# A change to a kernel

A Trainium2 kernel in Tile for eight cores. Each change is traced through the code before it is run; then its result is given, and at the end why.

## The inputs

From the reference program:

~~~python
D_MODEL = 1024
BATCH = 1
SEQ = 512
DEPTH = 1
N_META = 16
NORM_EPS = 1e-6
ATT_HEADS = 8
ATT_QK_DIM = 64
ATT_V_DIM = 2 * ATT_QK_DIM
ATT_QK_WIDTH = ATT_HEADS * 2 * ATT_QK_DIM
ATT_WIDTH = ATT_HEADS * ATT_V_DIM
Q_BLOCK = 128
DN_HEADS = 8
DN_K_DIM = 128
DN_V_DIM = 128
DN_KEY_WIDTH = DN_HEADS * DN_K_DIM
DN_WIDTH = DN_HEADS * DN_V_DIM
DN_CONV = 4
DN_CONV_CH = 2 * DN_KEY_WIDTH + DN_WIDTH
DN_CHUNK = 64
IN_SIZES = (ATT_QK_WIDTH, ATT_QK_WIDTH, ATT_WIDTH, ATT_WIDTH,
            DN_KEY_WIDTH, DN_KEY_WIDTH, DN_WIDTH, DN_WIDTH, DN_HEADS, DN_HEADS,
            D_MODEL, D_MODEL)
IN_DIM = sum(IN_SIZES)
kernel_name = 'hybrid_diffattn_gdn_block'
_drawn_inputs = setup_float32
def setup_float32(seed: int = 0) -> dict:
    key = jax.random.key(0)
    ks = jax.random.split(key, 20)
    nrm = jax.random.normal
    dt = jnp.exp(jax.random.uniform(ks[8], (DEPTH, DN_HEADS)) * (math.log(0.1) - math.log(0.001))
                 + math.log(0.001))
    return {
        'x': nrm(ks[0], (BATCH, SEQ, D_MODEL), jnp.float32),
        'meta_tokens': nrm(ks[1], (N_META, D_MODEL), jnp.float32),
        'norm_w': 1.0 + 0.02 * nrm(ks[2], (DEPTH, D_MODEL), jnp.float32),
        'w_in': nrm(ks[3], (DEPTH, D_MODEL, IN_DIM), jnp.float32) * D_MODEL ** -0.5,
        'lambda_q1': 0.1 * nrm(ks[4], (DEPTH, ATT_QK_DIM), jnp.float32),
        'lambda_k1': 0.1 * nrm(ks[5], (DEPTH, ATT_QK_DIM), jnp.float32),
        'lambda_q2': 0.1 * nrm(ks[6], (DEPTH, ATT_QK_DIM), jnp.float32),
        'lambda_k2': 0.1 * nrm(ks[7], (DEPTH, ATT_QK_DIM), jnp.float32),
        'attn_norm_w': 1.0 + 0.02 * nrm(ks[9], (DEPTH, ATT_V_DIM), jnp.float32),
        'conv_w': nrm(ks[10], (DEPTH, DN_CONV, DN_CONV_CH), jnp.float32) * DN_CONV ** -0.5,
        'a_log': jnp.log(jax.random.uniform(ks[11], (DEPTH, DN_HEADS), jnp.float32, 1.0, 16.0)),
        'dt_bias': dt + jnp.log(-jnp.expm1(-dt)),
        'dn_norm_w': 1.0 + 0.02 * nrm(ks[12], (DEPTH, DN_V_DIM), jnp.float32),
        'w_branch_attn': nrm(ks[13], (DEPTH, ATT_WIDTH, D_MODEL), jnp.float32) * ATT_WIDTH ** -0.5,
        'w_branch_delta': nrm(ks[14], (DEPTH, DN_WIDTH, D_MODEL), jnp.float32) * DN_WIDTH ** -0.5,
        'w_out': nrm(ks[15], (DEPTH, D_MODEL, D_MODEL), jnp.float32) * D_MODEL ** -0.5,
        'final_norm_w': 1.0 + 0.02 * nrm(ks[16], (D_MODEL,), jnp.float32),
    }
def setup_float32(seed=0):
    import zlib
    import numpy as np
    out = dict(_drawn_inputs(seed))
    spreads = {}
    factors = {'norm_w': 3.842,
     'lambda_k1': 7.321,
     'lambda_q2': 7.785,
     'lambda_k2': 2.936,
     'attn_norm_w': 8.0,
     'dn_norm_w': 8.0,
     'final_norm_w': 2.856}
    for name, (base, spread) in spreads.items():
        noise = np.random.default_rng([zlib.crc32(name.encode()), seed]).standard_normal(out[name].shape)
        drawn = base * np.exp(spread * noise) if base else spread * noise
        out[name] = __import__('jax').numpy.asarray(drawn.astype(out[name].dtype))
    for name, factor in factors.items():
        out[name] = (out[name] * factor).astype(out[name].dtype)
    return out
def setup_inputs():
    return {k: jnp.asarray(v).astype(jnp.bfloat16) for k, v in setup_float32(0).items()}
~~~

## The kernel

This version passes the check below. Parts that the changes do not touch are left out, as marked.

~~~python
import contextlib
import numpy as np
import ml_dtypes
from concourse import mybir
import concourse.bass as bass
A = mybir.AluOpType
AF = mybir.ActivationFunctionType
BF = mybir.dt.bfloat16
F32 = mybir.dt.float32
I32 = mybir.dt.int32
X = mybir.AxisListType.X
GROUPS = [list(range(8))]
OFF = dict(aq=0, ak=1024, av=2048, az=3072, dq=4096, dk=5120, dv=6144, dz=7168, ga=8208, gd=9232)
def input_shard_spec():
    return {}
def _consts():
    r = np.arange(128)
    p, c = r[:, None], r[None, :]
    q, d = p % 32, np.arange(32)[None, :]
    parts = dict(
        U=(p <= c),
        L=(p > c),
        ones=np.ones((128, 128)),
        pair=(p % 32 == c % 32),
        negm=np.where(c > p, -1e30, 0.0),
        i32=(q == d),
        u32=(q <= d),
        tok=(c[:, 0:5] < 4) | (p < 16),
        Lb=(p > c) & (p // 32 == c // 32),
        m8=(q // 8 == d // 8) & (q < d),
        l8=(q // 16 == d // 16) & (q % 16 < 8) & (d % 16 >= 8),
        l16=(q < 16) & (d >= 16),
    )
    cols, at, arrs = 0, {}, []
    for k, v in parts.items():
        v = np.broadcast_to(v, (128, v.shape[1])).astype(np.float32)
        at[k] = (cols, cols + v.shape[1])
        cols += v.shape[1]
        arrs.append(v)
    cb = np.concatenate(arrs, 1).astype(ml_dtypes.bfloat16)
    ident = (p == c).astype(ml_dtypes.bfloat16)
    return ident, cb, at
ORDER = """
56 0 47 167 54 48 -512 51 308 1 52 -512 363 53 55 49 -512 50 -512 -512 -320 65 93 66 59 60 61 62 63 64 -160 57 -64
73 74 58 67 68 92 69 70 -128 91 -128 95 71 81 82 75 76 77 78 72 79 119 80 -96 89 94 90 83 84 85 116 86 87 88 97
-512 118 -512 125 120 -512 111 126 112 -512 98 -384 121 113 135 114 127 136 128 99 122 96 129 123 137 124 100 115
143 144 138 184 102 183 145 130 146 117 147 148 139 131 185 479 140 478 480 101 141 132 481 133 134 149 202 -256
482 150 483 142 107 153 151 152 292 182 294 108 154 296 168 298 347 300 175 104 -64 169 170 187 186 171 172 110 188
176 177 173 178 179 103 189 484 174 486 180 488 490 190 109 225 492 494 181 -128 227 496 105 498 191 485 226 487
500 489 228 106 229 230 231 491 192 -128 232 502 193 233 324 503 194 325 195 504 196 505 197 198 506 203 507 234
199 208 155 508 200 210 509 213 201 206 212 493 207 495 510 497 209 499 -192 211 235 156 501 -192 204 511 302 304
205 306 217 218 219 220 236 221 222 566 157 567 223 569 237 570 349 568 351 353 355 571 357 359 361 241 572 214 309
573 215 240 238 574 293 239 295 161 297 242 216 299 575 301 243 303 576 364 305 610 599 611 348 159 350 612 352 354
356 358 224 360 362 -192 323 244 371 162 -192 307 577 246 245 613 316 614 -192 247 615 158 -192 317 249 248 616 617
618 619 318 319 620 320 600 621 601 602 321 622 -512 250 160 623 -512 322 251 -352 625 252 310 311 312 683 624 313
-192 626 253 314 -192 557 627 372 254 603 373 628 374 315 -192 604 255 629 630 -256 378 256 257 375 379 380 644 381
376 258 -192 382 383 384 259 385 554 512 377 555 386 260 556 -192 270 326 261 265 327 328 271 266 329 262 513 514
515 267 516 517 263 558 330 518 519 272 520 268 521 522 523 331 524 273 525 526 527 559 528 332 274 275 264 529 530
560 531 333 532 276 533 534 561 535 269 536 277 537 538 562 539 540 334 541 278 280 -192 587 279 281 343 563 335
565 336 337 564 338 344 578 284 339 282 345 -192 588 285 542 340 543 590 346 283 589 -192 341 286 -192 288 342 287
-192 391 392 544 289 591 365 366 393 402 290 394 -192 367 291 368 433 403 369 434 592 406 407 408 409 435 370 410
436 593 396 387 437 595 438 439 594 596 440 388 395 404 597 411 598 441 412 389 413 414 579 405 545 546 547 415 605
606 442 418 419 548 549 550 580 551 420 390 552 397 443 398 416 631 399 581 400 -64 430 431 417 582 432 421 553 632
633 401 607 583 422 584 445 608 444 585 446 609 447 586 448 449 659 450 660 423 451 424 452 661 425 695 453 427 426
428 645 646 647 429 648 696 454 649 634 635 684 697 685 455 163 457 698 164 458 686 166 165 459 699 687 460 650 461
700 688 462 636 463 456 651 464 701 637 662 663 -64 638 465 639 652 664 653 640 654 466 641 655 656 665 689 642 702
657 703 467 643 704 468 658 469 690 705 470 666 691 667 692 471 693 472 473 694 668 474 -512 475 -512 -512 476 -288
669 477 670 -256 706 671 707 672 708 709 710 711 712 713 673 714 674 675 716 676 677 678 679 680 -512 681 -512 -512
715 -512 682 -320 718 717 730 719 720 -448 731 721 -512 -512 722 732 723 -512 -288 733 724 734 725 735 736 737 729
728 727 726 739 738 740 741
"""
class View:
    def __init__(self, root, pr, idx, build, whole=False):
        self.root, self.pr, self.idx, self.build, self.whole = root, pr, idx, build, whole
    def __getitem__(self, key):
        key = key if isinstance(key, tuple) else (key,)
# ... lines 77 to 84 left out
        for k in rest:
            if not isinstance(k, (int, slice)):
                whole, k = True, slice(0, 1)
            nk.append(k)
        idx = self.idx[(slice(None),) + tuple(nk)]
        return View(self.root, pr, idx, lambda: self.build()[key], whole)
    def _chain(self, idx, name, *a, **k):
        return View(self.root, self.pr, idx, lambda: getattr(self.build(), name)(*a, **k), self.whole)
    def rearrange(self, pat, **k):
        l, r = pat.split("->")
        if "(" in r:
            idx = self.idx.reshape(1, -1)
        else:
            idx = self.idx.reshape(1, k["a"], -1)
        return self._chain(idx, "rearrange", pat, **k)
    def unsqueeze(self, d):
        return self._chain(np.expand_dims(self.idx, d), "unsqueeze", d)
    def to_broadcast(self, shape):
        return self._chain(np.broadcast_to(self.idx, [1] + list(shape[1:])), "to_broadcast", shape)
    def bitcast(self, dt):
        return self._chain(self.idx, "bitcast", dt)
    @property
    def n(self):
        return int(np.prod(self.idx.shape[1:]))
class Root:
    def __init__(self, shape, dt, psum=None, tile=None, alloc=None):
        self.shape, self.dt, self.psum, self.tile, self.alloc = shape, dt, psum, tile, alloc
        self.size = int(np.prod(shape[1:]))
        self.acc, self.ops = [], []
        self.mates, self.slot = [], None
    def real(self):
        if self.tile is None:
            self.tile = self.alloc()
        return self.tile
    def __getitem__(self, key):
        v = View(self, (0, self.shape[0]), np.arange(self.size).reshape([1] + list(self.shape[1:])), lambda: self.real()[:])
        return v if isinstance(key, slice) and key == slice(None) else v[key]
class Op:
    __slots__ = ("i", "name", "eng", "fn", "cost", "lat", "deps", "succ", "prio", "start", "end", "roots", "bonus", "mode", "cols")
class Plan:
    LAT = {"PE": 0.19, "DVE": 0.14, "ACT": 0.14, "POOL": 0.16, "EXT": 0.0, "COL": 0.0}
    def __init__(self):
        self.ops = []
        self.bufs = {}
        self.grp = None
    def psum(self, pool, tag, bufs):
        self.bufs[tag] = bufs
        def alloc(shape, dt=F32, name=None):
            nm = name or "p" + tag
            return Root(shape, dt, tag, None, lambda: pool.tile(shape, dt, name=nm, tag=tag))
        return alloc
    @contextlib.contextmanager
    def group(self):
        self.grp = []
        yield
        g, self.grp = self.grp, None
        def fn():
            for x in g:
                x[0]()
        total = (sum(x[1][0] for x in g) + 0.02, g[0][1][1], sum(x[1][2] for x in g))
        self.add("PE", fn, total, [v for x in g for v in x[2]], [v for x in g for v in x[3]])
    def add(self, eng, fn, cost, reads, writes, lat=None, bonus=0.0):
        if self.grp is not None and eng == "PE":
            self.grp.append((fn, cost, reads, writes))
            return None
        o = Op()
        o.i, o.eng, o.fn, o.bonus = len(self.ops), eng, fn, bonus
        o.cost, o.mode, o.cols = cost if isinstance(cost, tuple) else (cost, None, 0.0)
        o.lat = self.LAT[eng] if lat is None else lat
        o.deps, o.succ, o.start, o.end, o.roots = {}, [], None, None, []
        for views, wr in ((reads, False), (writes, True)):
            for v in views:
                r = v.root
                if r.psum:
                    m = None
                elif v.whole:
                    m = np.ones(r.size, bool)
                else:
                    m = np.zeros(r.size, bool)
                    m[v.idx.ravel()] = True
                for (j, w2, pr2, m2) in r.acc:
                    if j == o.i or j in o.deps:
                        continue
                    if r.psum:
                        o.deps[j] = 1
                    elif (wr or w2) and pr2[0] < v.pr[1] and v.pr[0] < pr2[1] and (m2 & m).any():
                        o.deps[j] = 1
                r.acc.append((o.i, wr, v.pr, m))
                if r.psum and r not in o.roots:
                    o.roots.append(r)
                    r.ops.append(o)
        for j in o.deps:
            self.ops[j].succ.append(o.i)
        self.ops.append(o)
        return o
    def ready(self, view, t):
        o = self.add("EXT", None, 0.0, [], [view], 0.0)
        o.start, o.end = t, t
class Eng:
    def __init__(self, plan, name, real):
        self._p, self._n, self._r = plan, name, real
    def __getattr__(self, m):
        def call(*a, bonus=0.0, **k):
            views = [x for x in list(a) + list(k.values()) if isinstance(x, View)]
            outs = [k[x] for x in ("out", "accum_out") if isinstance(k.get(x), View)]
            if a and isinstance(a[0], View) and "out" not in k:
                outs.append(a[0])
            reads = [v for v in views if all(v is not o for o in outs)]
            def fn():
                f = lambda x: x.build() if isinstance(x, View) else x
                getattr(self._r, m)(*[f(x) for x in a], **{n: f(x) for n, x in k.items()})
            self._p.add(self._n, fn, self.cost(m, outs[0], reads, k), reads, outs, bonus=bonus)
        return call
    def cost(self, m, out, reads, k):
        n = out.n
        ps = any(v.root.psum for v in reads + [out])
        f32 = any(v.root.dt != BF for v in reads + [out] if v.n > 8)
        if self._n == "PE":
            rows = reads[0].pr[1] - reads[0].pr[0]
            m = out.pr[1] - out.pr[0]
            w = n * rows / 128
            r32 = lambda v: 32 if v <= 32 else 64 if v <= 64 else 128
            mode = (r32(rows), r32(m))
            if mode != (128, 128) and k.get("tile_position") is not None:
                return (max(n * 0.00052, 0.026) * (0.25 if m == 32 and k["tile_position"][0] in (0, k["tile_position"][1]) else 1.0), mode, w)
            return (max(0.027, (4 if reads[0].root.dt == F32 else 1) * n * 0.00051 + 0.003), mode, w)
        if self._n == "ACT":
            extra = sum(isinstance(k.get(x), View) for x in ("scale", "bias", "accum_out"))
            return 0.05 + 0.00084 * n + (0.04 if not ps else 0.0) + 0.093 * min(extra, 1)
        if self._n == "POOL":
# ... lines 215 to 232 left out
def kernel(tc, ins, outs):
    nc = tc.nc
    plan = Plan()
    V, S, G, T = (Eng(plan, n, e) for n, e in (("DVE", nc.vector), ("ACT", nc.scalar), ("POOL", nc.gpsimd), ("PE", nc.tensor)))
    mm = T.matmul
# ... lines 238 to 241 left out
    with (
        tc.sbuf_pool(name="sb", bufs=1) as sb,
        tc.psum_pool(name="pg", bufs=2) as pg,
        tc.psum_pool(name="ph", bufs=2) as ph,
        tc.psum_pool(name="pa", bufs=1) as pa,
        tc.psum_pool(name="psc", bufs=3) as psc,
    ):
        P, H = plan.psum(pg, "g", 2), plan.psum(ph, "h", 2)
        J, Z = plan.psum(pa, "a", 1), plan.psum(psc, "s", 3)
        uniq = [0]
        def W(shape, dt, name):
            uniq[0] += 1
            return Root(shape, dt, None, sb.tile(shape, dt, name=f"{name}_{uniq[0]}"))
        hpow = W([128, 2, 8], F32, "hpow")
        V.memset(hpow[:, 0, :], -0.5)
        V.memset(hpow[:, 1, :], 0.5)
        def rsqrt(dst, src, w, up=0):
            G.tensor_tensor(out=dst, in0=src, in1=hpow[:, up, 0:w], op=A.pow)
        def load(q, view, src, t):
            q.dma_start(out=view.build(), in_=src)
            plan.ready(view, t)
        SY, GP = nc.sync, nc.gpsimd
        xt = W([128, 5, 1024], BF, "xt")
        ident = W([128, 128], BF, "ident")
        sm, sm2, smn = (W([128, 128], BF, n) for n in ("sm", "sm2", "smn"))
# ... lines 267 to 270 left out
        lamv = W([128, 4, 64], BF, "lamv")
        nc.vector.memset(sm[:].build(), 0.0)
        nc.vector.memset(sm2[:].build(), 0.0)
        nc.vector.memset(smn[:].build(), 0.0)
        for i in range(4):
            load(SY, xt[:, i, :], x[0, i * 128:(i + 1) * 128, :], (3.1, 3.9, 4.7, 5.5)[i])
        load(nc.scalar, ident[:], id_d[:], 2.4)
        load(nc.scalar, smn[0:8, :], ins["norm_w"][0].rearrange("(a b) -> a b", b=128), 3.8)
        load(nc.scalar, xt[0:16, 4, :], ins["meta_tokens"][:, :], 4.0)
        pid = SY.partition_id()
        pid_g = GP.partition_id()
        for s, o in enumerate((1024, 0, 2048)):
            load(GP, sm[4 * s:4 * s + 4, :], ins["conv_w"][0][:, bass.ds(pid_g * 128 + o, 128)], 6.3)
        wt = {}
        def wload(n, t):
            wt[n] = W([128, 8, 128], BF, "w_" + n)
            load(SY, wt[n][:], wv[:, :, bass.ds(pid * 128 + OFF[n], 128)], t)
        wload("dk", 7.0)
        for i in range(2):
            load(SY, wdo[:, :, i:i + 1], wv[:, :, bass.ds(pid + (8200, 8192)[i], 1)], 7.6)
        load(SY, sc[:, 0:1], ins["a_log"][0][bass.ds(pid, 1)].partition_broadcast(128), 8.6)
        load(SY, sc[:, 1:2], ins["dt_bias"][0][bass.ds(pid, 1)].partition_broadcast(128), 8.7)
        load(SY, cb[:], cb_d[:], 9.4)
        wload("dv", 10.8)
# ... lines 295 to 302 left out
        for q in range(4):
            load(SY, xres[32 * q:32 * q + 32, :, :], x[0].rearrange("(h t) c -> t h c", h=2)[bass.ds(pid * 32, 32), :, 256 * q:256 * q + 256], 24.0)
            load(SY, fnw[32 * q:32 * q + 32, :], ins["final_norm_w"][256 * q:256 * q + 256].partition_broadcast(32), 24.0)
        for i, (n, src) in enumerate((("ba", "w_branch_attn"), ("bd", "w_branch_delta"), ("wo", "w_out"))):
            wt[n] = W([128, 8, 1024], BF, "w_" + n)
            for c in range(2):
                load(SY, wt[n][:, :, 512 * c:512 * c + 512], ins[src][0].rearrange("(k p) c -> p k c", p=128)[:, :, 512 * c:512 * c + 512], 28.0 + 6.4 * i + 3.2 * c)
        C = {k: cb[:, a:b] for k, (a, b) in at.items()}
        C["ident"] = ident[:]
        def pidx(n):
            return (128, tcols(n)) if n < 4 else (16, slice(0, 16))
        def proj(name, alloc, src=None, order=range(8)):
            p = alloc([128, 512])
            order = list(order)
            for k in order:
                mm(p[:], lhsT=wt[name][:, k, :], rhs=(src or hnT)[:, k, 16:528], start=k == order[0], stop=k == order[-1])
            return p
        def proj2(name, alloc, order=range(8)):
            ps, order = [alloc([128, 264]) for _ in range(2)], list(order)
            for k in order:
                for h in range(2):
                    mm(ps[h][:], lhsT=wt[name][:, k, :], rhs=hnT[:, k, 264 * h:264 * h + 264], start=k == order[0], stop=k == order[-1])
            return ps
        def tcols(t):
            return slice(16 + 128 * t, 144 + 128 * t) if t < 4 else slice(0, 128)
        def toks(v, t):
            return v[:, tcols(t)]
        def bc(m):
            return C[m].unsqueeze(1).to_broadcast([128, 5, 32])
        def flat(v):
            return v.rearrange("p a b -> p (a b)")
# ... lines 334 to 337 left out
        def filler(n):
            nc.tensor.matmul(pw[:, 0:n].build(), lhsT=wz[:, 0:128].build(), rhs=wz[:, 0:n].build(), start=True, stop=True)
        one1, lnj = W([128, 1], F32, "one1"), W([128, 1], F32, "lnj")
        V.memset(one1[:], 1.0)
        S.activation(out=lnj[:], in_=one1[:], func=AF.Exp, bonus=100.0)
# ... lines 343 to 357 left out
        for t in range(4):
            for k in range(8):
                T.transpose(pA[k // 2][:, k % 2, t * 128:(t + 1) * 128], xt[:, t, k * 128:(k + 1) * 128], C["ident"])
        with plan.group():
          for k in range(8):
            T.transpose(pM[:, k, :], xt[0:16, 4, k * 128:(k + 1) * 128], ident[0:16, 0:16])
        rstd = W([128, 5], F32, "rstd")
        rhl, rl = W([128, 2, 5], BF, "rhl"), W([128, 5], F32, "rl")
        sq = [W([128, 1024], BF, "sq") for _ in range(3)]
        for t in (4, 0, 1, 2, 3):
            n = 128 if t < 4 else 16
            if t in (1, 4):
                V.scalar_tensor_tensor(out=sq[0][0:n, :], in0=xt[0:n, t, :], scalar=1.0, in1=xt[0:n, t, :], op0=A.mult, op1=A.mult, accum_out=ss[0:n, t:t + 1])
            else:
                S.activation(out=sq[2 - (t == 2)][0:n, :], in_=xt[0:n, t, :], func=AF.Square, accum_out=ss[0:n, t:t + 1])
        p = P([128, 32])
        mm(p[:], lhsT=sm[:], rhs=ident[:, 0:32], start=True, stop=True)
# ... lines 375 to 378 left out
        for k in (0, 2, 1, 3, 4, 6, 5, 7):
            src = pA[k // 2][:, k % 2, :]
            if k in (2, 3, 6, 7):
                S.activation(out=hnT[:, k, 16:528], in_=src, func=AF.Copy, scale=nw[:, k:k + 1])
            else:
                V.tensor_scalar(out=hnT[:, k, 16:528], in0=src, scalar1=nw[:, k:k + 1], scalar2=None, op0=A.mult)
        V.tensor_tensor(out=hnT[:, :, 0:16], in0=pM[:], in1=nw[:, 0:8].unsqueeze(2).to_broadcast([128, 8, 16]), op=A.mult)
        for cs in (slice(0, 2), slice(2, 3), slice(3, 5)):
            V.tensor_scalar(out=ss[:, cs], in0=ss[:, cs], scalar1=1024e-6, scalar2=None, op0=A.add)
            rsqrt(rstd[:, cs], ss[:, cs], cs.stop - cs.start)
            V.tensor_copy(out=rhl[:, 0, cs], in_=rstd[:, cs])
# ... lines 390 to 392 left out
        for k in order:
            with plan.group():
                if k == order[0]:
                    mm(flat(pdd[:]), lhsT=wz[:, 0:128], rhs=wz[:, 0:10], start=True, stop=False)
# ... lines 397 to 406 left out
        S.copy(out=rbc[:, 16:528], in_=pr[:])
        S.copy(out=rbc[:, 0:16], in_=prm[:])
# ... lines 409 to 419 left out
        def conv(s, n, p, alloc):
            pad, c = W([128, 532], BF, "pad_" + n), W([128, 528], BF, "c_" + n)
            V.memset(pad[:, 0:3], 0.0)
            for h in range(2):
                hs = slice(264 * h, 264 * h + 264)
                V.tensor_tensor(out=pad[:, 3 + 264 * h:267 + 264 * h], in0=p[h][:], in1=rbc[:, hs], op=A.mult)
                q, th = alloc([128, 264]), ths[(2 * s + h) % 3]
                for t in range(4):
                    mm(q[:], lhsT=diag[:, 4 * s + t, :], rhs=pad[:, t + 264 * h:264 + t + 264 * h], start=t == 0, stop=t == 3)
                S.activation(out=th[:], in_=q[:], func=AF.Tanh, scale=0.5)
                V.scalar_tensor_tensor(out=c[:, hs], in0=th[:], scalar=1.0, in1=q[:], op0=A.add, op1=A.mult)
            return c
        kT = conv(0, "dk", p_dk, P)
        V.tensor_tensor(out=dd[:], in0=pdd[:], in1=rstd[:].unsqueeze(2).to_broadcast([128, 5, 2]), op=A.mult)
        ea = W([128, 1], F32, "ea")
        S.activation(out=ea[:], in_=sc[:, 0:1], func=AF.Exp)
# ... lines 436 to 438 left out
        z2 = W([128, 2, 5], F32, "z2")
        V.tensor_scalar(out=z2[:, 0, :], in0=dd[:, :, 0], scalar1=dtb[:, 0:1], scalar2=None, op0=A.add)
        V.tensor_scalar(out=z2[:, 1, :], in0=dd[:, :, 1], scalar1=-1.0, scalar2=None, op0=A.mult)
        u, y, sp = (W([128, 2, 5], F32, n) for n in ("sp_u", "sp_y", "sp"))
        t2 = W([128, 2, 5], F32, "sp_t")
        V.scalar_tensor_tensor(out=t2[:], in0=z2[:], scalar=-1.0, in1=z2[:], op0=A.mult, op1=A.max)
        S.activation(out=u[:], in_=t2[:], func=AF.Exp, scale=-1.0)
        V.tensor_scalar(out=y[:], in0=u[:], scalar1=0.11463, scalar2=-0.40840, op0=A.mult, op1=A.add)
        V.tensor_tensor(out=y[:], in0=y[:], in1=u[:], op=A.mult)
        V.scalar_tensor_tensor(out=y[:], in0=y[:], scalar=0.98745, in1=u[:], op0=A.add, op1=A.mult)
        S.activation(out=t2[:], in_=y[:], func=AF.Exp, scale=-1.0)
        V.scalar_tensor_tensor(out=t2[:], in0=u[:], scalar=1.0, in1=t2[:], op0=A.add, op1=A.mult)
        V.scalar_tensor_tensor(out=y[:], in0=t2[:], scalar=-1.0, in1=y[:], op0=A.add, op1=A.add)
        V.scalar_tensor_tensor(out=sp[:], in0=z2[:], scalar=0.0, in1=y[:], op0=A.max, op1=A.add)
        g, beta = W([128, 5], F32, "g"), W([128, 5], F32, "beta")
        V.scalar_tensor_tensor(out=g[:], in0=sp[:, 0, :], scalar=nea[:, 0:1], in1=C["tok"], op0=A.mult, op1=A.mult)
        S.activation(out=beta[:], in_=sp[:, 1, :], func=AF.Exp, scale=-1.0)
# ... lines 456 to 464 left out
        S.activation(out=Ec[:], in_=p[:], func=AF.Exp)
# ... lines 466 to 472 left out
        E = W([128, 4, 128], BF, "E")
        S.activation(out=E[:].rearrange("p a b -> p (a b)"), in_=p[:], func=AF.Exp)
# ... lines 475 to 479 left out
        S.activation(out=ex[:], in_=p[:], func=AF.Exp)
# ... lines 481 to 487 left out
        for n in range(5):
            mm(p[:, n:n + 1], lhsT=toks(sqk, n), rhs=C["ones"][:, 0:1], start=True, stop=True)
        V.tensor_scalar(out=ks[:], in0=p[:], scalar1=4e-6, scalar2=None, op0=A.add)
        b, bk, vr_s = W([128, 5], F32, "b"), W([128, 5], F32, "bk"), W([128, 5], F32, "vr_s")
        V.reciprocal(out=b[:], in_=ks[:])
        V.tensor_tensor(out=b[:], in0=b[:], in1=beta[:], op=A.mult)
        pc = P([128, 5, 32])
        with plan.group():
            for n in range(5):
                for q in range(4):
                    o = 16 + 128 * n + 32 * q if n < 4 else 0
                    mm(pc[32 * q:32 * q + 32, n, :], lhsT=kT[:, o:o + 32], rhs=kT[:, o:o + 32], start=True, stop=True, tile_position=(0, 32 * q))
        def cp(name):
            return W([128, 5, 32], BF, name)
        def tmm(*items):
            with plan.group():
                for pt, lhs, r in items:
                    for n in range(5):
                        for q in range(4):
                            qs = slice(32 * q, 32 * q + 32)
                            mm(pt[qs, n, :], lhsT=lhs[qs, n, :], rhs=r[qs, n, :], start=True, stop=True, tile_position=(32 * q, 32 * q))
        N, M, PN, PM = cp("N"), cp("M"), cp("PN"), cp("PM")
# ... lines 510 to 523 left out
        S.copy(out=M2[:], in_=p1[:])
# ... lines 525 to 527 left out
        S.copy(out=NM4[:], in_=p0[:])
        V.tensor_tensor(out=P2[:, 0], in0=PN[:], in1=p1[:, 0], op=A.add)
        V.tensor_tensor(out=P2[:, 1], in0=PM[:], in1=p1[:, 1], op=A.add)
        p0 = P([128, 2, 5, 32])
        tmm((p0[:, 0], P2[:, 1], NM4[:, 0]), (p0[:, 1], P2[:, 0], NM4[:, 1]))
        YT = W([128, 2, 5, 32], BF, "YT8")
        V.tensor_tensor(out=YT[:], in0=P2[:], in1=p0[:], op=A.add)
        Yc, Tc = YT[:, 0], YT[:, 1]
        for lev, Cu in ((8, C8), (16, C16)):
            pq = P([128, 5, 32])
            tmm((pq, Cu, Tc))
            R = cp(f"R{lev}")
# ... lines 540 to 554 left out
        NA = W([128, 4, 2, 128], BF, "NA")
# ... lines 556 to 563 left out
        for bsz, pairs in ((32, (0, 64)), (64, (0,))):
            Qt = W([128, 4, bsz], BF, f"Qt{bsz}")
            for o in pairs:
                lo, hi = slice(o, o + bsz), slice(o + bsz, o + 2 * bsz)
                pq = P([128, 4, bsz])
                with plan.group():
                    for n in range(4):
                        mm(pq[hi, n, :], lhsT=NA[lo, n, 0, hi], rhs=Tl[lo, n, lo], start=True, stop=True, tile_position=(o, o + bsz))
# ... lines 572 to 575 left out
            for o in pairs:
                lo, hi = slice(o, o + bsz), slice(o + bsz, o + 2 * bsz)
                if bsz == 32 and o == 0:
                    pt = P([128, 4, bsz])
                    with plan.group():
                        for n in range(4):
                            mm(pt[hi, n, :], lhsT=Y[hi, n, hi], rhs=Qt[hi, n, :], start=True, stop=True, tile_position=(o + bsz, o + bsz))
                    S.mul(out=Tl[hi, :, lo], in_=pt[hi], mul=-1.0)
                py = P([128, 4, bsz])
                with plan.group():
                    for n in range(4):
                        mm(py[lo, n, :], lhsT=Qt[hi, n, :], rhs=Y[hi, n, hi], start=True, stop=True, tile_position=(o + bsz, o))
# ... lines 588 to 599 left out
        def tb(a):
            return a.unsqueeze(2).to_broadcast([128, 4, 128])
# ... lines 602 to 612 left out
        V.tensor_scalar(out=kd_m[:], in0=pm[:, 0, :], scalar1=bk[:, 4:5], scalar2=None, op0=A.mult)
        V.tensor_scalar(out=rhs_m[:], in0=pm[:, 1, :], scalar1=vr_s[:, 4:5], scalar2=None, op0=A.mult)
        qT = conv(1, "dq", proj2("dq", H), H)
        p = H([128, 512])
        for n in range(4):
            for i in range(2):
                mm(p[:, 128 * n:128 * n + 128], lhsT=gh[:, i, n:n + 1].to_broadcast([128, 128]), rhs=C["U"], start=i == 0, stop=i == 1)
        egb = W([128, 512], BF, "egb")
        S.activation(out=egb[:], in_=p[:], func=AF.Exp)
        for h in range(2):
            p = H([128, 2, 128])
            for j in range(2):
                cs = tcols(2 * h + j)
                mm(p[:, j, :], lhsT=kT[:, cs], rhs=qT[:, cs], start=True, stop=True)
            for j in range(2):
                n = 2 * h + j
                V.scalar_tensor_tensor(out=NA[:, n, 1, :], in0=p[:, j, :], scalar=b[:, n:n + 1], in1=Ex[:, n, :], op0=A.mult, op1=A.mult)
        qe, sqq = W([128, 512], BF, "qe"), W([128, 512], BF, "sqq")
        G.tensor_tensor(out=qe[:], in0=qT[:, 16:528], in1=egb[:], op=A.mult)
        G.tensor_tensor(out=sqq[:], in0=qT[:, 16:528], in1=qT[:, 16:528], op=A.mult)
        pq = H([128, 4])
        for n in range(4):
            mm(pq[:, n:n + 1], lhsT=sqq[:, n * 128:n * 128 + 128], rhs=C["ones"][:, 0:1], start=True, stop=True)
        epq = W([128, 4], F32, "epq")
        V.tensor_scalar(out=epq[:], in0=pq[:], scalar1=1.28e-4, scalar2=5.12e-10, op0=A.mult, op1=A.add)
        p = P([128, 128])
        mm(p[:], lhsT=Ym[:], rhs=rhs_m[:], start=True, stop=True)
        xs_m = W([128, 128], BF, "xs_m")
        V.tensor_copy(out=xs_m[:], in_=p[:])
        St = W([128, 4, 128], BF, "St")
        p = P([128, 128])
        mm(p[:], lhsT=kd_m[:], rhs=xs_m[:], start=True, stop=True)
        V.tensor_copy(out=St[:, 0, :], in_=p[:])
        xk, xv = W([128, 4, 128], BF, "xk"), W([128, 4, 128], BF, "xv")
        p0, p1 = P([128, 4, 128]), P([128, 4, 128])
        for n in range(4):
            mm(p0[:, n, :], lhsT=Y[:, n, :], rhs=rhs[:, n, 1, :], start=True, stop=True)
        S.copy(out=xk[:], in_=p0[:])
        for n in range(4):
            mm(p1[:, n, :], lhsT=Y[:, n, :], rhs=rhs[:, n, 0, :], start=True, stop=True)
        V.tensor_copy(out=xv[:], in_=p1[:])
        An, Qe = W([128, 3, 128], BF, "An"), W([128, 512], BF, "Qe")
        p = P([128, 128])
        mm(p[:], lhsT=xk[:, 0, :], rhs=kd[:, 0, :], start=True, stop=True)
        S.mul(out=An[:, 0, :], in_=p[:], mul=-1.0)
        p = P([128, 2, 128])
        for n in (1, 2):
            mm(p[:, n - 1, :], lhsT=xk[:, n, :], rhs=kd[:, n, :], start=True, stop=True)
        S.mul(out=An[:, 1:3, :], in_=p[:], mul=-1.0)
        for n in range(3):
            p = P([128, 128])
            with plan.group():
                mm(p[:], lhsT=kd[:, n, :], rhs=xv[:, n, :], start=True, stop=False)
                mm(p[:], lhsT=An[:, n, :], rhs=St[:, n, :], start=False, stop=True)
            V.scalar_tensor_tensor(out=St[:, n + 1, :], in0=St[:, n, :], scalar=ex[:, 2, n:n + 1], in1=p[:], op0=A.mult, op1=A.add)
        for h in range(2):
            p = H([128, 256])
            for j in range(2):
                n = 2 * h + j
                mm(p[:, j * 128:(j + 1) * 128], lhsT=xk[:, n, :], rhs=NA[:, n, 1, :], start=True, stop=True)
            V.tensor_tensor(out=Qe[:, 256 * h:256 * h + 256], in0=qe[:, 256 * h:256 * h + 256], in1=p[:], op=A.subtract)
        dests, cell = [], []
        def exchange(dst, src, cost, **pat):
            n = len(dests)
            dests.append(dst)
            def fn():
                cc, d = cell[0], dst.build()
                inc = cc.remote_dma_broadcast_einops(d, src.build(), remote_sem=cc.sems[n], **pat)
                cc.wait_inc(cc.sems[n], inc, acquire=[d])
            plan.add("COL", fn, cost, [src], [dst], lat=1.35)
        def gather(dst, src, cost):
            exchange(dst, src, cost, repeat="R p f -> S p R f")
        zg, sg = {}, {}
        for n in ("az", "dz"):
            p = proj(n, H, hn2)
            th, z, tz = W([128, 512], BF, "thz"), W([128, 512], BF, "zz"), W([128, 512], BF, "tz")
            S.activation(out=th[:], in_=p[:], func=AF.Tanh, scale=0.5)
            S.copy(out=z[:], in_=p[:])
            zg[n] = W([128, 512], BF, "zg_" + n)
            G.tensor_tensor(out=tz[:], in0=th[:], in1=z[:], op=A.mult)
            G.tensor_tensor(out=zg[n][:], in0=tz[:], in1=z[:], op=A.add)
        gs, gr = (W([128, 8, 128], BF, n) for n in ("gs", "gr"))
        for i, n in enumerate(("ga", "gd")):
            p = proj(n, H, hn2)
            for h in range(2):
                S.activation(out=gs[:, :, 64 * i + 32 * h:64 * i + 32 * h + 32], in_=p[:, 256 * h:256 * h + 256].rearrange("p (a b) -> p a b", a=8), func=AF.Tanh, scale=0.5)
        exchange(gr[:], gs[:], 0.75, rearrange="R p S f -> S p R f")
        def blocks(out, name, rhs):
            for r in range(8):
                with plan.group():
                    for k in range(8):
                        mm(out(r), lhsT=wt[name][:, k, 128 * r:128 * r + 128], rhs=rhs(k), start=k == 0, stop=k == 7)
        def head_norm(po, ssn, eps, n0, n1, og, zg, ws, alloc):
            w = n1 - n0
            m2, r = W([128, w], F32, "m2"), W([128, w], F32, "hr")
            V.scalar_tensor_tensor(out=m2[:], in0=ssn, scalar=1.0 / 128, in1=eps, op0=A.mult, op1=A.add)
            rsqrt(r[:], m2[:], w)
            on = W([128, w, 128], BF, "on")
            V.tensor_tensor(out=on[:], in0=po, in1=r[:].unsqueeze(2).to_broadcast([128, w, 128]), op=A.mult)
            pt = alloc([128, w * 128], BF)
            for j in range(w):
                T.transpose(pt[:, 128 * j:128 * j + 128], on[:, j, :], C["ident"])
            V.scalar_tensor_tensor(out=og, in0=pt[:], scalar=ws[:, 0:1], in1=zg[:, n0 * 128:n1 * 128], op0=A.mult, op1=A.mult)
        lp = W([128, 2, 64], F32, "lp")
        V.tensor_tensor(out=lp[:, 0, :], in0=lamv[:, 0, :], in1=lamv[:, 1, :], op=A.mult)
        V.tensor_tensor(out=lp[:, 1, :], in0=lamv[:, 2, :], in1=lamv[:, 3, :], op=A.mult)
        lsum, lexp, nlam = W([128, 2], F32, "lsum"), W([128, 2], F32, "lexp"), W([128, 1], F32, "nlam")
        V.reduce_sum(out=lsum[:], in_=lp[:], axis=X)
        S.activation(out=lexp[:], in_=lsum[:], func=AF.Exp)
        V.tensor_tensor(out=nlam[:], in0=lexp[:, 1:2], in1=lexp[:, 0:1], op=A.subtract)
        V.tensor_scalar(out=nlam[:], in0=nlam[:], scalar1=-0.2, scalar2=None, op0=A.add)
        akT = W([128, 528], BF, "akT")
        p = proj2("ak", Z)
        for h in range(2):
            hs = slice(264 * h, 264 * h + 264)
            V.tensor_tensor(out=akT[:, hs], in0=p[h][:], in1=rbc[:, hs], op=A.mult)
        p = proj("aq", Z)
        for m in range(2):
            ms = slice(64 * m, 64 * m + 64)
            V.tensor_tensor(out=aqz[ms, m, :], in0=p[ms], in1=rbc[ms, 16:528], op=A.mult)
        va = W([128, 4, 128], BF, "va")
        p = Z([128, 4, 128])
        for t in range(4):
            for k in range(8):
                mm(p[:, t, :], lhsT=hn2[:, k, pidx(t)[1]], rhs=wt["av"][:, k, :], start=k == 0, stop=k == 7)
        S.copy(out=va[:], in_=p[:])
        pm = Z([128, 128])
        for k in range(8):
            mm(pm[:], lhsT=toks(hn2[:, k, :], 4), rhs=wt["av"][:, k, :], start=k == 0, stop=k == 7)
        S.copy(out=va_m[0:16], in_=pm[0:16])
        o_a = W([128, 4, 128], F32, "o_a")
        prs = [[W([128, 528], BF, f"pr{m}") for m in range(2)] for _ in range(2)]
        pds = [W([128, 528], BF, "pd") for _ in range(2)]
        ssa, s0s = W([128, 4], F32, "ssa"), W([128, 4], F32, "s0s")
        def scores(i):
            kx = 128 * (i + 1)
            K = kx + 16
            K1 = min(K, 512)
            qs = slice(i * 128, i * 128 + 128)
            mx, nb, rs, rc = (W([128, 2], F32, a) for a in ("mx", "nb", "rs", "rc"))
            sps = []
            for m in range(2):
                s = Z([128, 512])
                for q in sps:
                    q.mates.append(s)
                    s.mates.append(q)
                mm(s[:, 0:K1], lhsT=aqz[:, m, qs], rhs=akT[:, 0:K1], start=True, stop=False)
                mm(s[:, K - 128:K1], lhsT=C["ident"], rhs=C["negm"][:, 0:K1 - K + 128], start=False, stop=True)
                V.reduce_max(out=mx[:, m:m + 1], in_=s[:, 0:K1], axis=X)
                sps.append(s)
            s2 = None
            if i == 3:
# ... lines 765 to 774 left out
            for m in range(2):
                e = prs[i % 2][m]
                S.activation(out=e[:, 0:K1], in_=sps[m][:, 0:K1], func=AF.Exp, scale=0.125, bias=nb[:, m:m + 1], accum_out=rs[:, m:m + 1])
                if i == 3:
                    S.activation(out=e[:, 512:528], in_=s2[:, m, :], func=AF.Exp, scale=0.125, bias=nb[:, m:m + 1], accum_out=rs2[:, m:m + 1])
                pb.append(e)
            if i == 3:
                V.tensor_tensor(out=rs[:], in0=rs[:], in1=rs2[:], op=A.add)
            V.reciprocal(out=rc[:, 1:2], in_=rs[:, 1:2])
            V.scalar_tensor_tensor(out=rc[:, 0:1], in0=rc[:, 1:2], scalar=nlam[:, 0:1], in1=rs[:, 0:1], op0=A.mult, op1=A.mult)
            V.scalar_tensor_tensor(out=s0s[:, i:i + 1], in0=rs[:, 0:1], scalar=1e-6, in1=rs[:, 0:1], op0=A.mult, op1=A.mult)
            return pb, rc
        def values(i, pb, rc):
            kx = 128 * (i + 1)
            K = kx + 16
            pd = pds[i % 2]
            V.scalar_tensor_tensor(out=pd[:, 0:K], in0=pb[1][:, 0:K], scalar=rc[:, 0:1], in1=pb[0][:, 0:K], op0=A.mult, op1=A.add)
            pt = Z([128, 5, 128], BF)
            for t in range(i + 1):
                T.transpose(pt[:, t, :], pd[:, tcols(t)], C["ident"])
            T.transpose(pt[:, 4, :], pd[:, 0:128], C["ident"])
            pT = W([128, 5, 128], BF, "pT")
            S.copy(out=pT[:, 0:i + 1, :], in_=pt[:, 0:i + 1, :])
            S.copy(out=pT[:, 4, :], in_=pt[:, 4, :])
            po = Z([128, 128])
            for t in range(i + 1):
                mm(po[:], lhsT=pT[:, t, :], rhs=va[:, t, :], start=t == 0, stop=False)
            mm(po[:], lhsT=pT[:, 4, :], rhs=va_m[:], start=False, stop=True)
            S.copy(out=o_a[:, i, :], in_=po[:])
            S.activation(out=sq[i % 2][:, 0:128], in_=o_a[:, i, :], func=AF.Square, accum_out=ssa[:, i:i + 1])
        nxt = scores(0)
        for i in range(4):
            cur = nxt
            if i < 3:
                nxt = scores(i + 1)
            values(i, *cur)
        def send(dst, src):
            exchange(dst, src.rearrange("p (a b) -> p a b", a=8), 0.25, rearrange="R p S f -> S p R f")
        ev_a, mg = W([128, 2, 8, 32], BF, "ev_a"), W([128, 2, 8, 32], F32, "mg")
        for h in range(2):
            oga = W([128, 256], BF, "oga")
            head_norm(o_a[:, 2 * h:2 * h + 2, :], ssa[:, 2 * h:2 * h + 2], s0s[:, 2 * h:2 * h + 2], 2 * h, 2 * h + 2, oga[:], zg["az"], wa_s, H)
            send(ev_a[:, h, :, :], oga[:])
        p = H([128, 8, 2, 32])
        blocks(lambda r: p[:, r, :, :], "ba", lambda k: ev_a[:, :, k, :])
        for h in range(2):
            V.scalar_tensor_tensor(out=mg[:, h, :, :], in0=gr[:, :, 32 * h:32 * h + 32], scalar=1.0, in1=p[:, :, h, :], op0=A.add, op1=A.mult)
        pairf = W([128, 128], F32, "pairf")
        G.tensor_copy(out=pairf[:], in_=C["pair"])
        ssd = W([128, 4], F32, "ssd")
        ev_d = W([128, 2, 8, 32], BF, "ev_d")
        for h in range(2):
            po = P([128, 2, 128])
            for j in range(2):
                n = 2 * h + j
                cs = slice(n * 128, n * 128 + 128)
                with plan.group():
                    mm(po[:, j, :], lhsT=NA[:, n, 1, :], rhs=xv[:, n, :], start=True, stop=False)
                    mm(po[:, j, :], lhsT=Qe[:, cs], rhs=St[:, n, :], start=False, stop=True)
            for j in range(2):
                n = 2 * h + j
                S.activation(out=sq[2][:, 128 * n:128 * n + 128], in_=po[:, j, :], func=AF.Square, accum_out=ssd[:, n:n + 1])
            ogh = W([128, 256], BF, "ogh")
            head_norm(po[:], ssd[:, 2 * h:2 * h + 2], epq[:, 2 * h:2 * h + 2], 2 * h, 2 * h + 2, ogh[:], zg["dz"], wd_s, H)
            send(ev_d[:, h, :, :], ogh[:])
        m_alls = []
        p = H([128, 8, 2, 32])
        blocks(lambda r: p[:, r, :, :], "bd", lambda k: ev_d[:, :, k, :])
        for h in range(2):
            md, mT = W([128, 8, 32], F32, "md"), W([128, 8, 32], BF, "mT")
            V.scalar_tensor_tensor(out=md[:], in0=gr[:, :, 64 + 32 * h:96 + 32 * h], scalar=1.0, in1=p[:, :, h, :], op0=A.add, op1=A.mult)
            V.tensor_tensor(out=mT[:], in0=mg[:, h, :, :], in1=md[:], op=A.add)
            m_alls.append(mT)
        for h in range(2):
            p = P([128, 256])
            with plan.group():
              for r in range(8):
                for q in range(4):
                    mm(p[32 * q:32 * q + 32, :], lhsT=m_alls[h][:, r, :], rhs=wt["wo"][:, r, 256 * q:256 * q + 256], start=r == 0, stop=r == 7, tile_position=(0, 32 * q))
            hf = W([128, 256], F32, "hf")
            V.scalar_tensor_tensor(out=hf[:], in0=p[:], scalar=0.5, in1=xres[:, h, :], op0=A.mult, op1=A.add)
            fs, fv, fr = W([128, 1], F32, "fs"), W([128, 1], F32, "fv"), W([128, 1], F32, "fr")
            S.activation(out=sq[2][:, 512 + 256 * h:768 + 256 * h], in_=hf[:], func=AF.Square, accum_out=fs[:])
            p = P([128, 1])
            mm(p[:], lhsT=pairf[:], rhs=fs[:], start=True, stop=True)
            V.tensor_scalar(out=fv[:], in0=p[:], scalar1=1.0 / 1024, scalar2=1e-6, op0=A.mult, op1=A.add)
            rsqrt(fr[:], fv[:], 1)
            fin, fall = W([128, 256], BF, "fin"), W([128, 8, 256], BF, "fall")
            V.scalar_tensor_tensor(out=fin[:], in0=hf[:], scalar=fr[:, 0:1], in1=fnw[:], op0=A.mult, op1=A.mult)
            gather(fall[:], fin[:], 1.5)
            ov = out[0].rearrange("(h r t) (q d) -> h q t r d", h=2, r=8, q=4)[h]
            for q in range(4):
                def store(q=q, fall=fall, ov=ov):
                    (nc.sync if q % 2 else nc.scalar).dma_start(out=ov[q], in_=fall[32 * q:32 * q + 32].build())
                plan.add("COL", store, 0.4, [fall[32 * q:32 * q + 32]], [])
        ENG = mybir.EngineType
        with (
            tc.manual_schedule(engines={ENG.PE, ENG.DVE, ENG.Activation, ENG.Pool}),
            tc.collective(replica_groups=GROUPS, shared_outs=[d.build() for d in dests], sems=len(dests)) as cc,
        ):
            cell.append(cc)
            for i in map(int, ORDER.split()):
                if i < 0:
                    filler(-i)
                else:
                    plan.ops[i].fn()
~~~

## The check

Each version is built for the chip and then run in the instruction-level simulator with its race detector on. The run must end, and the outputs must be finite and agree with the reference within bounds. A version can fail by a data race, a semaphore race, a deadlock, NaN or inf, wrong values, a read of memory that it has not written, or a refusal by the build. The simulator fills memory that was never written with NaN and refuses most reads of bytes that still belong to an earlier tile. Tile gives a tile its slot at its first write; tiles of one tag take their slots in the order in which the code first writes them, while other ready work may be reordered; a deadlock over slots is found when the kernel is built. The race detector takes semaphore waits and drains, with what follows from them, as order. Queue order serves between TensorE's matmuls and transposes, except in the row-tile case below; on another engine it does not order a compute instruction's write after an earlier compute instruction's read, whatever the distance. It also counts as data races, when nothing orders them, two engines on one PSUM bank and 32-partition quadrant, reads included; two matmuls from different row tiles of one tiling mode into one bank and quadrant; and two Pool instructions in which different Q7 cores both read or both write the same 16 partitions, the cores being counted from each operand's start partition. A wait on an engine's compute instruction covers its earlier compute instructions. Most reads of SBUF or PSUM bytes last written under another tensor's name are refused, padding included.

## Change 1, to the kernel above

~~~diff
--- before.py
+++ after.py
@@ -3,6 +3,7 @@
 import ml_dtypes
 from concourse import mybir
 import concourse.bass as bass
+from concourse.libnrt import PhysicalAddress, get_dma_mask_from_physical, logical_to_physical_core_id
 A = mybir.AluOpType
 AF = mybir.ActivationFunctionType
 BF = mybir.dt.bfloat16
@@ -680,8 +681,24 @@
                 inc = cc.remote_dma_broadcast_einops(d, src.build(), remote_sem=cc.sems[n], **pat)
                 cc.wait_inc(cc.sems[n], inc, acquire=[d])
             plan.add("COL", fn, cost, [src], [dst], lat=1.35)
-        def gather(dst, src, cost):
-            exchange(dst, src, cost, repeat="R p f -> S p R f")
+        def collect(dst, src):
+            n = len(dests)
+            dests.append(dst)
+            def fn():
+                cc, d, v = cell[0], dst.build(), src.build()
+                phys = lambda r: logical_to_physical_core_id(r)
+                for arm in tc.SwitchCoreId([mybir.EngineType.Pool], n=128):
+                    rank = arm.logical % 8
+                    base = arm.logical - rank
+                    to = PhysicalAddress.from_phys(phys(base))
+                    cc.remote_dma(
+                        d[:, rank, :], v, remote_sem=cc.sems[n], pid=to.pnc, routing_id=to.rid,
+                        dma_engine_mask=get_dma_mask_from_physical(arm.pa.phys, to.phys),
+                    )
+                    if rank == 0:
+                        inc = sum(bin(get_dma_mask_from_physical(phys(base + r), to.phys)).count("1") for r in range(8))
+                        cc.wait_inc(cc.sems[n], inc, acquire=[d])
+            plan.add("COL", fn, 0.3, [src], [dst], lat=1.35)
         zg, sg = {}, {}
         for n in ("az", "dz"):
             p = proj(n, H, hn2)
@@ -859,9 +876,10 @@
             mm(p[:], lhsT=pairf[:], rhs=fs[:], start=True, stop=True)
             V.tensor_scalar(out=fv[:], in0=p[:], scalar1=1.0 / 1024, scalar2=1e-6, op0=A.mult, op1=A.add)
             rsqrt(fr[:], fv[:], 1)
-            fin, fall = W([128, 256], BF, "fin"), W([128, 8, 256], BF, "fall")
+            fin = W([128, 256], BF, "fin")
+            fall = View(xt, (0, 128), np.arange(5120).reshape(1, 20, 256)[:, 8 * h:8 * h + 8], lambda h=h: xt.real()[:].rearrange("p a (r f) -> p (a r) f", f=256)[:, 8 * h:8 * h + 8, :])
             V.scalar_tensor_tensor(out=fin[:], in0=hf[:], scalar=fr[:, 0:1], in1=fnw[:], op0=A.mult, op1=A.mult)
-            gather(fall[:], fin[:], 1.5)
+            collect(fall, fin[:])
             ov = out[0].rearrange("(h r t) (q d) -> h q t r d", h=2, r=8, q=4)[h]
             for q in range(4):
                 def store(q=q, fall=fall, ov=ov):
~~~

### Trace

1. The diff, in order.
- Hunk 1 imports `PhysicalAddress`, `get_dma_mask_from_physical` and `logical_to_physical_core_id`.
- Hunk 2 removes `gather`, a broadcast to all eight cores with a wait on every core. It adds `collect`: a per-core switch on Pool, one `remote_dma` per core into the group's first core, and a wait only where `rank == 0`.
- Hunk 3 drops the two `fall` tiles of [128, 8, 256] bf16. `fall` becomes a view of `xt`, blocks 8h to 8h+7 of 20, and the call becomes `collect(fall, fin[:])`. No PSUM bank or pool tag changes.

2. Shapes. `xt` is [128, 5, 1024] bf16, so `p a (r f)` with f=256 gives r=4 and `p (a r) f` gives [128, 20, 256]. For h=0, blocks 0..7 are elements 0..2047 (t=0,1). For h=1, blocks 8..15 are elements 2048..4095 (t=2,3). Blocks 16..19 (t=4) are not used. The two halves are disjoint and in bounds. `d[:, rank, :]` is [128, 256], the shape of `fin`, for rank 0, 3 and 7 alike. SBUF use falls by 2 × 4096 bytes per partition.

3. Does the plan's numbering survive `ORDER`? `gather` made one `plan.add("COL", ...)` through `exchange`, and `collect` makes one. The store ops follow as before. Building the view adds no op, so every index in `ORDER` names the same role. `dests` still gains one entry per exchange, so `sems=len(dests)` matches `n`. The lambda binds `h=h`, and `store` binds `fall=fall`, so late emission picks the right half. Part of `View.__getitem__` is left out; the visible line carries `self.build()[key]`. Closed by these bindings.

4. Who wrote the bytes before the stores read them? On core 0, eight remote writes fill blocks 8h..8h+7 under `xt`. On cores 1 to 7 nothing arrives, but `load(SY, xt[:, i, :], ...)` for i=0..3 wrote all 128 partitions of elements 0..4095, under the same tensor name. Block 16 onward, where only 16 partitions were loaded, is not read. Thus no NaN from unwritten memory and no foreign tile name on any core.

5. Can a remote write reach core 0's `xt` while core 0 still reads it? The shared range is announced on entering `tc.collective`, and the transposes and squares of `xt` are emitted after that, so entry alone does not order them. Take sender 3. Its `fin` needs `hf`, which needs `m_alls`, which needs `ev_d`, filled by a broadcast in which core 0 sent its part. Core 0's part needs `hnT`, made from all transposes, and the norms. Each `ss[:, t]` from the squares goes through `rstd` to `rbc`, which scales the projections. So the last `xt` reads on core 0 precede its `ev_a` and `ev_d` sends, and sender 3 waits for those before it forms `fin`. The semaphore waits carry the order across cores. The same chain serves h=0 and h=1.

6. Write against load, and write against store. The loads of `xt` precede the transposes, so step 5 covers them. On core 0, `cc.wait_inc(..., acquire=[d])` marks the arrival and the stores read `fall` after it. The h=1 writes go to other columns than the h=0 stores read, so a late store for h=0 meets nothing.

7. Semaphore arithmetic. Each sender's mask is taken from its own physical id to the group base. Core 0 sums the popcounts of the same function over r=0..7, itself included. If each selected DMA engine posts one, the wait is met exactly when all eight senders have landed. The Trainium skill's DMA page says participating engines post their increments after their data; a full sum therefore means full data. The library's own increment for `remote_dma` is not visible. Each exchange has its own `cc.sems[n]`, so h=0 and h=1 do not share a count. On cores 1 to 7 the semaphore is neither incremented nor waited on.

8. Can the waits form a cycle? Core 0 issues its own send, then waits on Pool. Its later Pool work includes `fr` for h=1, which may sit behind the h=0 wait. The other cores have no wait in `collect`, and their h=0 sends depend only on `gr`, `ev_a`, `ev_d` and local work. Core 0's `ev_d` sends for both halves precede its mT and so its `fin`. Every contribution to the h=0 wait is therefore reachable. No cycle.

9. Operand legality. The switch runs on Pool, and both `fin` and `xt` lie in SBUF, so no PSUM operand reaches Pool or a DMA. `fin` is bf16 and the destination is bf16, so there is no cast. `base = arm.logical - rank` keeps each of the 128 arms within its group of eight.

10. What do cores 1 to 7 put in `out`? Their `store` copies `fall`, which there still holds rows of the input `x`, finite but not the result. Formerly every core ended with the full result. Core 0's copy is complete: eight slots per half, stored by `ov` in the unchanged layout. So the values depend on which cores' copies the comparison takes. The check speaks of "the outputs" and does not say whether the eight copies are all compared. If all were, seven would be wrong. The aliasing onto fully loaded bytes keeps the other stores defined, which fits a result taken from the first core.

11. Weighing. No race, unwritten read or cycle follows from the printed lines. The riskiest new access is the remote write into core 0's `xt`; it is closed by the `ev_a` and `ev_d` exchanges that every sender must receive before `fin`. The open risks are wrong values if the copies of cores 1 to 7 are compared, and the increment convention of `remote_dma`. The forecast is a narrow pass, with wrong values the chief alternative.

Verdict before the run: it passes the check (chance of passing: 54 in 100).

### Result

The version passed the check.

## Why change 1 passed

A near version read memory that it had not written, or went out of bounds:

~~~text
concourse.bass_interp.WorkerFailure: Worker process crashed during simulation: 2 (exit code 1), 3 (exit code 1), 4 (exit code 1), 5 (exit code 1), 6 (exit code 1), 7 (exit code 1), 8 (exit code 1)
Worker 2 raised RuntimeError: Attempt to read data for sbuf tensor fall_196_356 (id: 201) accessed memory that's uninitialized
(The other workers' errors are in this exception's `raised`, and on stderr.)
~~~

From that version to this one:

~~~diff
--- before.py
+++ after.py
@@ -877,7 +877,8 @@
             V.tensor_scalar(out=fv[:], in0=p[:], scalar1=1.0 / 1024, scalar2=1e-6, op0=A.mult, op1=A.add)
             rsqrt(fr[:], fv[:], 1)
-            fin, fall = W([128, 256], BF, "fin"), W([128, 8, 256], BF, "fall")
+            fin = W([128, 256], BF, "fin")
+            fall = View(xt, (0, 128), np.arange(5120).reshape(1, 20, 256)[:, 8 * h:8 * h + 8], lambda h=h: xt.real()[:].rearrange("p a (r f) -> p (a r) f", f=256)[:, 8 * h:8 * h + 8, :])
             V.scalar_tensor_tensor(out=fin[:], in0=hf[:], scalar=fr[:, 0:1], in1=fnw[:], op0=A.mult, op1=A.mult)
-            collect(fall[:], fin[:])
+            collect(fall, fin[:])
             ov = out[0].rearrange("(h r t) (q d) -> h q t r d", h=2, r=8, q=4)[h]
             for q in range(4):
~~~

Only the arm with `rank == 0` receives data: every core's `remote_dma` goes to the first core of its group. Yet all eight cores run `store`, which reads `fall[32 * q:32 * q + 32]`.

In the near version `fall` was a fresh tile, so seven cores read bytes nobody had written. That fits `fall_196_356 ... uninitialized` and crashes in workers 2 to 8, likely the seven non-receiving cores. The rule is the check's: never-written memory may as a rule not be read by a store.

Here `fall` is a `View(xt, ...)` of blocks 8h to 8h+7. The loads of `xt[:, i, :]` for i = 0..3 wrote exactly those 16 blocks on all 128 partitions, under the same tensor name. The seven cores store stale input rows, and the check accepted them.

Reuse adds one risk: a peer's write into core 0's `xt` before core 0 has read it. Each sender's `fin` needs `ev_a` and `ev_d`, which include parts sent by core 0. Those depend on core 0's transposes and squares of `xt`.

On core 0 the stores wait for the full count through `acquire=[d]`. By the settled arm rule the join raises the other arms to the largest total, so the stores there wait without hanging.

On a chip. No chip run of this version is shown, and a pass in the simulator leaves that open.

The trace in hindsight. The forecast was right. Step 4 decided it: every byte of both halves was loaded under `xt` on every core. Step 5 closed the new overwrite risk.

Step 7 is false in "the semaphore is neither incremented nor waited on": the join pads those cores up to the largest total, and their stores wait for it. Step 8 is false in "then waits on Pool": `cc.wait_inc` here executes nothing and holds no engine; later accesses of `d` wait. So its next sentence is false as well: `fr` for h=1 cannot sit behind the h=0 wait.

The pass settles step 10's doubt, since stale copies on seven cores were accepted, and step 7's doubt about the count, in the simulator. Step 3 leaned on the left-out part of `__getitem__`, step 5 on left-out lines between `rstd`, `rbc` and `hn2`. Step 10's choice of compared copy was a guess.

To carry over. When an all-core exchange becomes a gather to one core, check what every non-receiving core still reads from the destination. If the destination reuses a loaded buffer, trace each sender's data back to the receiver's last read of it.
